# A change to a kernel

A Trainium2 kernel in raw Bass. Each change is traced through the code before it is run; then its result is given, and at the end why.

## The inputs

From the reference program:

~~~python
D_MODEL = 1024
BATCH = 1
SEQ = 512
DEPTH = 1
N_HEADS = 8
HEAD_DIM = 64
ATTN_WIDTH = N_HEADS * HEAD_DIM
KV_RANK = 128
IDX_HEADS = 8
IDX_DIM = 64
TOPK_MAX = 256
Q_BLOCK = 128
CHUNK = 128
GMLP_GROUPS = 4
GMLP_GROUP_DIM = 128
GMLP_WIDTH = GMLP_GROUPS * GMLP_GROUP_DIM
NUM_BUCKETS = 32
MAX_DISTANCE = 128
N_GROUPS = 4
EXPERTS_PER_GROUP = 8
N_EXPERTS = N_GROUPS * EXPERTS_PER_GROUP
TOP_K_INNER = 2
D_FF_EXPERT = 256
EPS = 1e-6
IN_SIZES = (ATTN_WIDTH, KV_RANK, IDX_HEADS * IDX_DIM, IDX_DIM, IDX_HEADS, GMLP_WIDTH, GMLP_WIDTH, D_MODEL, D_MODEL)
IN_COLS = ATTN_WIDTH + KV_RANK + IDX_HEADS * IDX_DIM + IDX_DIM + IDX_HEADS + 2 * GMLP_WIDTH + 2 * D_MODEL
DEPTH_2 = 2
N_HEADS_2 = 16
ATTN_WIDTH_2 = N_HEADS_2 * HEAD_DIM
DILATED_PATTERNS = ((128, 1), (512, 4), (2048, 16))
N_GROUPS_2 = len(DILATED_PATTERNS)
FOX_Q_BLOCK = 128
ROT_DIM = HEAD_DIM // 4
ROPE_THETA = 500000.0
D_FF = -(-8 * D_MODEL // (3 * 256)) * 256
RMS_EPS = 1e-6
NEG_INF = -1e30
def setup_inputs(seed=0):
    out = dict(first_inputs(seed))
    for name, value in second_inputs(seed + 1).items():
        if name != "x":
            out[name + "_2"] = value
    return out
def setup_inputs(seed=0):
    import zlib
    import numpy as np
    out = dict(_drawn_inputs(seed))
    spreads = {}
    factors = {'kv_norm_g': 4.367,
     'ln_v_g': 8.0,
     'ln_v_b': 5.228,
     'b_spatial': 8.0,
     'norm1_g': 3.17,
     'router_expert_b': 2.69,
     'final_norm_g': 4.301,
     'a_norm_2': 8.0,
     'b_norm_2': 6.675,
     'final_norm_2': 7.146,
     'ffn_norm_2': 5.805}
    for name, (base, spread) in spreads.items():
        noise = np.random.default_rng([zlib.crc32(name.encode()), seed]).standard_normal(out[name].shape)
        drawn = base * np.exp(spread * noise) if base else spread * noise
        out[name] = __import__('jax').numpy.asarray(drawn.astype(out[name].dtype))
    for name, factor in factors.items():
        out[name] = (out[name] * factor).astype(out[name].dtype)
    return out
~~~

## The kernel

This version passes the check below. Parts that the changes do not touch are left out, as marked.

~~~python
import concourse.bass as bass
from concourse import mybir
from contextlib import ExitStack
F32 = mybir.dt.float32
F32R = mybir.dt.float32r
I32 = mybir.dt.int32
ALU = mybir.AluOpType
ACT = mybir.ActivationFunctionType
AXX = mybir.AxisListType.X
P = 128
T = 512
NT = T // P
# ... lines 13 to 33 left out
C_IDENT = 0
# ... lines 35 to 60 left out
def two_blocks_kernel(nc, a):
# ... lines 62 to 76 left out
    r12 = small("r12", [P, 2, NT])
# ... lines 78 to 174 left out
    both = at("both", AR + 26.75, [P, NT, NE], F32R)
# ... lines 176 to 186 left out
    w_first = at("w_first", AR + 32, [P, 3, 2048])
    w_ring = [at("w_ring0", AR, [P, 3, 2048]), at("w_ring1", AR + 56, [P, 3, 2048])]
    up_high = at("up_high", 45, [P, 2, KD, 2 * FE], F32R)
    up_low = at("up_low", 77, [P, 2, KD, 2 * FE], F32R)
    xg = at("xg", 29, [R, 2, D])
    xt = at("xt", AR + 24, [P, 2, KD, 2 * R], F32R)
    lower = at("lower", AR + 81, [R, 2 * FE])
    gated = at("gated", AR + 83, [R, 2 * FE])
    sg = at("sg", AR + 85, [R, FE])
    he = at("he", AR + 86, [R, FE])
    het = at("het", AR + 87, [P, 2, R])
    y_out = at("y_out", AR + 88, [R, 2, D])
    y_in = at("y_in", AR, [P, 2, NT, D])
    gw1 = at("gw1", AR + 32, [P, D])
    gw2 = at("gw2", AR + 64, [P, D])
    qk = at("qk", AR, [P, 8, HALF])
    dqT = at("dqT", AR + 16, [P, 4, T])
    dkT = at("dkT", AR + 24, [P, 4, T])
    o_st = at("o_st", AR + 32, [P, NT, HALF])
    dV = at("dV", AR + 64, [P, 2, NT, HALF])
    rot = at("rot", AR + 40, [P, 4, 4, 8, 8])
    dsc = at("dsc", AR + 48, [P, 3, T])
    dPT = at("dPT", AR + 54, [P, 3, T])
    og_b = [at("og_b0", AR + 44, [P, 2, HALF]), at("og_b1", AR + 60, [P, 2, HALF])]
    act_high = at("act_high", AR, [P, 8, T], F32R)
    act_low = at("act_low", AR + 16, [P, 8, T], F32R)
    silu = at("silu", AR + 32, [P, 2, T])
    gu = at("gu", AR + 36, [P, 2, T])
    fqT = [at("fqT0", AR, [P, 2, T]), at("fqT1", AR + 12, [P, 2, T])]
    fkT = [at("fkT0", AR + 4, [P, 2, T]), at("fkT1", AR + 16, [P, 2, T])]
    fV = [at("fV0", AR + 8, [P, NT, QUAD * DH]), at("fV1", AR + 20, [P, NT, QUAD * DH])]
    ncb = [at("ncb0", AR + 24, [P, QUAD, T]), at("ncb1", AR + 32, [P, QUAD, T])]
    o_high = at("o_high", AR + 40, [P, KD, T], F32R)
    o_low = at("o_low", AR + 56, [P, KD, T], F32R)
    fo_tok = at("fo_tok", AR + 72, [P, NT, QUAD * DH])
    fsc = at("fsc", AR + 76, [P, 3, T])
    fPT = at("fPT", AR + 82, [P, 2, T])
    fw_raw = at("fw_raw", AR + 40, [P, KD, 16])
    fw_split = at("fw_split", AR + 40.5, [P, KD, 32], F32R)
    fb = at("fb", AR + 41.5, [P, 16])
    lgT = at("lgT", AR + 86, [32, T])
    fz = at("fz", AR + 93.75, [P, NT, 16])
    fm = at("fm", AR + 94, [P, NT, 16])
    fe = at("fe", AR + 94.25, [P, NT, 16])
    cT = at("cT", AR + 94.75, [16, T])
    d_band = nc.dram_tensor("d_band", [HH, P * BAND], F32, kind="Internal").ap()
    d_rows = nc.dram_tensor("d_rows", [2 * T, D], F32, kind="Internal").ap()
# ... lines 234 to 240 stand in the diff
    TB = bank[4:6]
    SB = bank[6:8]
    S3 = [bank[6], bank[7], bank[2]]
    T3 = [bank[4], bank[5], bank[3]]
    ident = cst[:, C_IDENT:C_IDENT + P]
    ones = cst[:, C_ONES:C_ONES + P]
    def sem(name):
        return ctx.enter_context(nc.semaphore(name))
    tile0_loaded = sem("tile0_loaded")
    tile1_loaded = sem("tile1_loaded")
    tile2_loaded = sem("tile2_loaded")
    tile3_loaded = sem("tile3_loaded")
    ident_loaded = sem("ident_loaded")
    q_high = sem("q_high")
    q_low = sem("q_low")
    cst_loaded = sem("cst_loaded")
    vec_loaded = sem("vec_loaded")
    gcol_loaded = sem("gcol_loaded")
    band_vec_loaded = sem("band_vec_loaded")
    raw0 = sem("raw0")
    raw1 = sem("raw1")
    high_done = sem("high_done")
    low_done = sem("low_done")
    block_used = sem("block_used")
    phase_done = sem("phase_done")
    dve_step = sem("dve_step")
    act_step = sem("act_step")
    nm_squares = sem("nm_squares")
    eps_made = sem("eps_made")
    nm_root = sem("nm_root")
    nm_rows = sem("nm_rows")
    turned = sem("turned")
    turn_high = sem("turn_high")
    turn_free = sem("turn_free")
    relb_wide_done = sem("relb_wide_done")
    band_psum = sem("band_psum")
    band_copied = sem("band_copied")
    band_stored = sem("band_stored")
    toep_loaded = sem("toep_loaded")
    in_out = sem("in_out")
    misc_copied = sem("misc_copied")
    in_evac = sem("in_evac")
    ln_loaded = sem("ln_loaded")
    ck_mean = sem("ck_mean")
    ck_root = sem("ck_root")
    uk_loaded = sem("uk_loaded")
    ix_scores = sem("ix_scores")
# ... lines 288 to 307 left out
    at_copied = sem("at_copied")
    at_out = sem("at_out")
    at_done = sem("at_done")
    x_again = sem("x_again")
    pj_out = sem("pj_out")
    pj_free = sem("pj_free")
    pj_sum = sem("pj_sum")
    pj_high = sem("pj_high")
    pj_low = sem("pj_low")
    wo_out = sem("wo_out")
    wo_free = sem("wo_free")
    rows_stored = sem("rows_stored")
    gains_loaded = sem("gains_loaded")
    rt_loaded = sem("rt_loaded")
    rt_g_made = sem("rt_g_made")
    rt_out = sem("rt_out")
    rt_exp_in = sem("rt_exp_in")
    rt_exp = sem("rt_exp")
    rt_ready = sem("rt_ready")
    rt_counted = sem("rt_counted")
    m_part = sem("m_part")
    rt_slots = sem("rt_slots")
    m_first = sem("m_first")
    m_high = sem("m_high")
    m_low = sem("m_low")
    m_xt_high = sem("m_xt_high")
    m_lower = sem("m_lower")
    m_gated = sem("m_gated")
    rt_tables = sem("rt_tables")
    m_up00 = sem("m_up00")
    m_up01 = sem("m_up01")
    m_up10 = sem("m_up10")
    m_up11 = sem("m_up11")
    m_dn0 = sem("m_dn0")
    m_dn1 = sem("m_dn1")
    m_gath0 = sem("m_gath0")
    m_gath1 = sem("m_gath1")
    m_scat0 = sem("m_scat0")
    m_scat1 = sem("m_scat1")
    m_turned = sem("m_turned")
    m_xt = sem("m_xt")
    m_het = sem("m_het")
    m_gu = sem("m_gu")
    m_silu = sem("m_silu")
    m_he = sem("m_he")
    m_he_turned = sem("m_he_turned")
    m_down = sem("m_down")
    m_y = sem("m_y")
# ... lines 356 to 361 stand in the diff
    dl_rot = sem("dl_rot")
    dl_stored0 = sem("dl_stored0")
    dl_stored1 = sem("dl_stored1")
    dl_ms_stored = sem("dl_ms_stored")
    mg_ms_loaded = sem("mg_ms_loaded")
    mg_a_loaded = sem("mg_a_loaded")
    mg_b_loaded = sem("mg_b_loaded")
    mg_exp_in = sem("mg_exp_in")
    mg_exp = sem("mg_exp")
    mg_scaled = sem("mg_scaled")
    mg_done = sem("mg_done")
    ao_high = sem("ao_high")
    ao_out = sem("ao_out")
    ao_free = sem("ao_free")
    ff_out = sem("ff_out")
    ff_silu = sem("ff_silu")
    ff_mul = sem("ff_mul")
    ff_high = sem("ff_high")
    ff_low = sem("ff_low")
    ff_down_out = sem("ff_down_out")
    ff_down_free = sem("ff_down_free")
    fo_loaded = sem("fo_loaded")
    fo_high = sem("fo_high")
    fo_lowd = sem("fo_lowd")
    fo_logit = sem("fo_logit")
    fo_e_in = sem("fo_e_in")
    fo_l = sem("fo_l")
    qi_high = sem("qi_high")
    fo_f = sem("fo_f")
    fo_c = sem("fo_c")
    fo_row = sem("fo_row")
    fo_ncb0 = sem("fo_ncb0")
    fo_ncb1 = sem("fo_ncb1")
    masks_made = sem("masks_made")
    ix_masked = sem("ix_masked")
    fo_out = sem("fo_out")
    fo_evac = sem("fo_evac")
    bo_out = sem("bo_out")
    bo_free = sem("bo_free")
    out_stored = sem("out_stored")
    raw_loaded = [raw0, raw1]
    tile_loaded = [tile0_loaded, tile1_loaded, tile2_loaded, tile3_loaded]
    fo_ncb = [fo_ncb0, fo_ncb1]
    m_up = [[m_up00, m_up01], [m_up10, m_up11]]
    m_dn = [m_dn0, m_dn1]
    block = ctx.enter_context(nc.Block())
    def shaped(t, slot, k):
        return t[:, slot, :].rearrange("p (k n) -> p k n", k=k)
# ... lines 410 to 441 left out
    AO_FILL += [("last", 0, 0), ("tile", 1), ("last", 1, 0), ("last", 0, 1), ("tile", 2), ("last", 1, 1),
                ("last", 0, 2), ("tile", 3), ("last", 1, 2), ("last", 0, 3), ("last", 1, 3)]
# ... lines 444 to 463 left out
    def _(sp):
# ... lines 465 to 494 left out
        sp.wait_ge(nm_rows, NT)
# ... lines 496 to 555 left out
        for t in range(NT):
            sp.wait_ge(nm_rows, NT + t + 1)
# ... lines 558 to 576 left out
        sp.wait_ge(rt_tables, 1)
        n_less = sp.value_load(trips[0:1, 1:2], min_val=NE // 2 - 1, max_val=TRIPS - 1)
        n_less2 = sp.value_load(trips[0:1, 2:3], min_val=NE // 2 - 2, max_val=TRIPS - 2)
        next_up(3, 1)
        next_up(4, 0)
        sp.wait_ge(m_down, 1)
        sp.dma_start(gw1[:, :], a["final_norm_g"].partition_broadcast(P)).then_inc(gains_loaded, 16)
        with sp.Fori(2, n_less) as i:
            next_down(2 * i - 1, 1)
            next_up(2 * i + 1, 1)
            next_down(2 * i, 0)
            next_up(2 * i + 2, 0)
        next_down(2 * n_less2 + 1, 1)
        next_up(2 * n_less2 + 3, 1)
        next_down(2 * n_less2 + 2, 0)
        next_down(2 * n_less2 + 3, 1)
        sp.wait_ge(xg_free, 1)
        load_wide(B_DIL + 1, a["a_w_in_2"][0], 4, 3 * D * GROUP_ORDER[0])
        sp.wait_ge(phase_done, 3 * 6)
        for piece, cols in enumerate(Y_COLS):
            for k in range(2):
                landed = tile_loaded[k if piece == 0 else piece + 1]
                sp.dma_start(y_in[:, k, :, cols], d_y[k * T:(k + 1) * T, cols].rearrange("(t p) n -> p t n", p=P))\
                  .then_inc(landed, 16)
        def dil_block(v, kind, kh):
            load_wide(B_DIL + (v * 3 + kind) * 2 + kh, a["a_w_in_2"][0], 4 * kh,
                      3 * D * group_of(v) + kind * D + HALF * (v // 3))
        def stored_rows(hf, i):
            sp.wait_ge(dl_stored0, 32 * (2 * hf + i + 1))
            sp.wait_ge(dl_stored1, 32 * (2 * hf + i + 1))
            sp.wait_ge(x_again, 32)
            if hf:
                sp.wait_ge(mg_done, NT)
            for t in range(NT):
                dst = xn[:, t, HALF:D] if i == 0 else og_b[t // 2][:, t % 2, :]
                sp.dma_start(dst, d_o[i, t * P:(t + 1) * P, HALF * hf:HALF * hf + HALF])\
                  .then_inc(mg_a_loaded if i == 0 else mg_b_loaded, 16)
        def stored_sums(hf):
            sp.wait_ge(dl_ms_stored, 64 * (hf + 1))
            if hf:
                sp.wait_ge(mg_done, NT)
            for i in range(2):
                for kind in range(2):
                    sp.dma_start(msm[:, kind, 1 + i, :].rearrange("p (t h) -> p t h", h=HH),
                                 d_ms[hf, i, kind].rearrange("(t p) h -> p t h", p=P)).then_inc(mg_ms_loaded, 16)
        for v in range(6):
            for kind in range(3):
# ... lines 624 to 635 stand in the diff
                    if v % 3 == 2 and kind == 1 and kh == 0:
                        stored_rows(v // 3, 0)
                    if v == 3 and kind == 1 and kh == 0:
                        stored_sums(0)
                        stored_rows(0, 1)
        for half in range(2):
            load_wide(B_AOUT + half, a["a_w_out_2"][0], 0, 512 * half)
        load_wide(B_AOUT + 2, a["a_w_out_2"][0], 4, 0)
        stored_sums(1)
        stored_rows(1, 1)
        load_wide(B_AOUT + 3, a["a_w_out_2"][0], 4, 512)
        w_b = a["b_w_in_2"][0]
        def ffn_loads(l):
            w_gu, w_dn = by_k(a["ffn_w_gu_2"][l]), a["ffn_w_down_2"][l]
            for r, chunks in enumerate(FF_ROUNDS):
                n0 = B_FFN[l] + FF_BLOCK[r]
                with sp.Fori(0, chunks // 2) as i:
                    for c in range(2):
                        slot = (n0 + c) % 2
                        dst = shaped(raw, slot, 8)
                        col = P * (FF_CHUNK[r] + c) + 2 * P * i
                        load(n0 + c + 2 * i, slot, [(dst[:, :, 0:P], w_gu[:, :, bass.ds(col, P)]),
                                                    (dst[:, :, P:2 * P], w_gu[:, :, bass.ds(col + FF, P)])])
                if l == 0 and r == 0:
                    sp.wait_ge(dl_rot, 12)
                    sp.dma_start(fw_raw[:, :, :], by_k(w_b)[:, :, 3 * D:3 * D + 16]).then_inc(fo_loaded, 16)
                    sp.dma_start(fb[:, :], a["b_f_2"][0].partition_broadcast(P)).then_inc(fo_loaded, 16)
                for half in range(2):
                    for i in range(2):
                        n = n0 + chunks + 2 * half + i
                        k0, kn = ffn_part(r, half, i)
                        k0 += FF_CHUNK[r]
                        dst = shaped(raw, n % 2, 4)
                        src = by_k(w_dn)
                        load(n, n % 2, [(dst[:, k:k + kn // 2, :],
                                         src[:, k0 + k:k0 + k + kn // 2, 512 * half:512 * half + 512])
                                        for k in (0, kn // 2)])
        ffn_loads(0)
        def fox_load(r, kind):
            load_tall(B_FOX + 3 * r + kind, w_b, kind * D + 256 * r)
        def decay_rows(r):
            sp.dma_start(ncb[r % 2][:, :, :], d_c[QUAD * r:QUAD * r + QUAD, :].partition_broadcast(P))\
              .then_inc(fo_ncb[r % 2], 16)
        fox_load(0, 0)
        fox_load(0, 1)
        fox_load(0, 2)
# ... lines 682 to 688 stand in the diff
            if r > 1:
                fox_load(r, 0)
                sp.wait_ge(at_max, 96 + 16 * (r - 1))
                decay_rows(r)
            fox_load(r, 1)
            fox_load(r, 2)
        for kh in range(2):
            for half in range(2):
                load_wide(B_BOUT + 2 * kh + half, a["b_w_out_2"][0], 4 * kh, 512 * half)
        ffn_loads(1)
        sp.dma_start(gw2[:, :], a["final_norm_2"].partition_broadcast(P)).then_inc(gains_loaded, 16)
        for t in range(NT):
            sp.wait_ge(nm_rows, 7 * NT + t + 1)
            sp.dma_start(a["out"][0, t * P:(t + 1) * P, :], xn[:, t, :]).then_inc(out_stored, 16)
        sp.wait_ge(out_stored, 16 * NT)
    @block.tensor
    def _(pe):
        def phase_mark():
            pe.drain().then_inc(phase_done, 1)
        def phase_end(k):
            phase_mark()
            pe.wait_ge(phase_done, 3 * k)
        def pass3(out, sta, mov, start, stop):
            pe.matmul(out, sta[0], mov[0], start=start, stop=False)
            pe.matmul(out, sta[0], mov[1], start=False, stop=False)
            return pe.matmul(out, sta[1], mov[0], start=False, stop=stop)
        def narrow(out, split, mov, n, k):
            def high_part():
                return pe.matmul(out, split[:, k, :], mov[0], start=(k == 0), stop=(k == KD - 1))
            def low_part():
                return pe.matmul(out[0:n, :], split[:, k, 0:n], mov[1], start=False, stop=False)
            if k == 0:
                high_part()
                return low_part()
            low_part()
            return high_part()
        def weights(slot, k):
            return shaped(w_high, slot, k), shaped(w_low, slot, k)
        def block_ready(n):
            pe.wait_ge(low_done, n + 1)
        def keep_clock(n, place=SB[1], cols=512):
            for _ in range(n):
                pe.matmul(place[:, 0:cols], ident, cst[:, 0:cols], start=True, stop=True)
        chunk = [0]
        def turn(tiles):
            m = chunk[0]
            chunk[0] += 1
            if m >= 2:
                pe.wait_ge(turn_free, m - 1)
            for t, src in enumerate(tiles):
                last = pe.transpose(TB[m % 2][:, t * P:(t + 1) * P], src, ident)
            last.then_inc(turned, 1)
        def first_turns(rows, ready, clock=True):
# ... lines 742 to 744 left out
            for tiles in (range(NT - 1), range(NT - 1, NT)):
                ready(tiles[-1] + 1)
                for c in range(2):
                    for t in tiles:
                        last = pe.transpose(TB[(chunk[0] + c) % 2][:, t * P:(t + 1) * P],
                                            rows[:, t, c * P:(c + 1) * P], ident)
# ... lines 751 to 755 left out
        def turn_norm(r, product):
            first = chunk[0]
            first_turns(xn, lambda n: pe.wait_ge(nm_rows, NT * r + n), r > 0)
# ... lines 759 to 783 left out
        def tall(n, j0, before=None):
# ... lines 785 to 812 left out
        def bias_row(h):
# ... lines 814 to 817 left out
            pe.matmul(SB[0][:, 0:T], relb_wide[:, h, :], onehot_r[:, 0:T], start=True, stop=True)
            pe.matmul(SB[1][:, 0:P], relb_wide[:, h, :], onehot_r[:, T:BAND], start=True, stop=True)\
# ... lines 820 to 828 left out
        for kh in range(2):
            by_rows(B_V + kh, 4, hh, 4 * kh, 4, G, lambda t: in_free(12 + t), in_out, kh == 0, kh == 1)
# ... lines 831 to 833 left out
        def index_scores(unit):
# ... lines 835 to 838 left out
            out, cols, k = SB[unit % 2], slice(qt * P, (qt + 1) * P), (qt + 1) * P
# ... lines 840 to 884 left out
        for t in range(NT):
            pe.matmul((SB + TB)[t][:, :], ckvT[:, t * P:(t + 1) * P], w_uv[:, :], start=True, stop=True)\
              .then_inc(kv_out, 1)
        def attend(base, tile0, q_, k_, v_, sc_, pt_, mask, steps, each, heads=HH, turns=0):
# ... lines 889 to 901 left out
            def turn_probs(u):
# ... lines 903 to 905 left out
                for kt in range(u // heads + 1):
                    last = pe.transpose(T3[u % deep][:, kt * P:(kt + 1) * P],
                                        sc_[:, u % 3, kt * P:(kt + 1) * P], ident)
# ... lines 909 to 984 left out
        for half in range(2):
            for kh in range(2):
                if half == 0:
                    pe.wait_ge(pj_low, 4 * kh + 4)
# ... lines 989 to 993 left out
                by_rows(B_WOUT + 2 * half + kh, 4, (merged_high[kh], merged_low[kh]), 0, 4, G, wait_free, wo_out,
                        kh == 0, kh == 1)
# ... lines 996 to 1012 left out
        keep_clock(4, TB[0])
        pe.wait_ge(rt_ready, 1)
        for q in range(NT):
            last = pe.matmul(SB[1][0:NE, 0:8], both[:, q, :], ones_r[:, 0:8], start=(q == 0), stop=(q == NT - 1))
        last.then_inc(rt_counted, 1)
        for t in range(NT):
            for q in range(t + 1):
                last = pe.matmul(SB[0][:, t * NE:(t + 1) * NE], ones_r[:, :] if q < t else tris_r[:, :],
# ... lines 1021 to 1026 left out
        keep_clock(2, TB[0])
        pe.wait_ge(rt_ready, 3)
        for c in range(2 * NT):
            last = pe.matmul(SB[0][0:R, 0:SLOTS], row_hot[:, c, :], slot_hot[:, c, :], start=(c == 0), stop=(c == 2 * NT - 1))
        last.then_inc(rt_counted, 1)
        keep_clock(4, TB[0])
# ... lines 1033 to 1037 left out
        def turn_rows(j, b):
            for k in range(KD):
                last = pe.transpose(TB[b][:, k * R:(k + 1) * R], xg[:, b, k * P:(k + 1) * P], ident[0:R, 0:R])
            last.then_inc(m_turned, 1)
        def turn_he():
            for c in range(2):
                last = pe.transpose(SB[0][:, c * R:(c + 1) * R], he[:, c * P:(c + 1) * P], ident[0:R, 0:R])
# ... lines 1045 to 1094 left out
        pe.matmul(SB[1][0:R, 0:R], ident[:, 0:R], ident[:, 0:R], start=True, stop=True)
# ... lines 1096 to 1103 left out
        def project(v, i, between=None):
            kind, q = divmod(i, 4)
            pair, kh = slot_parts(v, q)
            n = B_DIL + (v * 3 + kind) * 2 + kh
# ... lines 1108 to 1110 left out
            for t in (2 * pair, 2 * pair + 1):
                m = 12 * v + 4 * kind + t
                if kh == 0 and v:
                    pe.wait_ge(dl_evac, m - 1)
                elif kh == 0 and kind and m >= 6:
                    pe.wait_ge(dl_evac, m - 5)
                for k in range(4):
                    sta = [tokens(x, 4 * kh + k, t, order_of(v)) for x in hh]
                    last = pass3(bank_of(v, kind, t)[:, :], sta, (wh[:, k, :], wl[:, k, :]),
                                 kh + k == 0, kh == 1 and k == 3)
                if kh == 1:
# ... lines 1122 to 1142 left out
                    turn_some(half)
                project(v, i, middle)
                turn_some(whole)
        def first_four(c):
            if c % 4 == 0:
                block_ready(B_DIL + c // 4)
            wh, wl = weights((B_DIL + c // 4) % 2, 4)
            for t in range(NT):
                last = pass3(bank_of(0, 0, t)[:, :], [tokens(x, c, t, order_of(0)) for x in hh],
                             (wh[:, c % 4, :], wl[:, c % 4, :]), c == 0, c == KD - 1)
                if c == KD - 1:
                    last.then_inc(dl_out, 1)
            if c == 3:
                last.then_inc(block_used, 1)
        ao_steps = [(f, k) for f, n in enumerate(AO_LENGTH) for k in range(n)]
        last_turns = ao_steps.index((AO_FILL.index(("tile", NT - 1)), 0))
        ao_steps.insert(last_turns + 2, ao_steps.pop(last_turns))
        def out_step(f, k):
            what, out = AO_FILL[f], G[2 + f % 2]
            if k == 0 and f >= 2:
                pe.wait_ge(ao_free, f - 1)
            if what[0] == "chunk":
                pe.wait_ge(mg_done, NT)
                c = what[1]
                for t in range(NT):
                    last = pe.transpose(out[:, t * P:(t + 1) * P], xn[:, t, c * P:(c + 1) * P], ident)
            elif what[0] == "tile":
                t = what[1]
                pe.wait_ge(mg_done, NT + t + 1)
                for c in range(4):
                    last = pe.transpose(out[:, c * P:(c + 1) * P], xn[:, t, HALF + c * P:HALF + (c + 1) * P], ident)
            else:
                half, t = what[1:]
                k0 = 0 if what[0] == "first" else 4
                if k == 0:
                    pe.wait_ge(ao_free, 4 if k0 == 0 else AO_FILL.index(("tile", t)) + 1)
                    block_ready(B_AOUT + k0 // 2 + half)
                wh, wl = weights((B_AOUT + k0 // 2 + half) % 2, 4)
                last = pass3(out[:, :], [tokens(x, k0 + k, t, 0) for x in hh], (wh[:, k, :], wl[:, k, :]),
                             k == 0, k == 3)
            if k == AO_LENGTH[f] - 1:
                last.then_inc(ao_out, 1)
        first = chunk[0]
        first_turns(X, lambda n: pe.wait_ge(y_summed, n))
        for c in range(2, KD + 2):
            pe.wait_ge(turn_free, first + c - 1)
            first_four(c - 2)
            if c in (2, 4):
# ... lines 1191 to 1196 stand in the diff
        unit0 = 32
        for v in range(6):
            g = group_of(v)
            hu = 2 if g == 0 else 4
            per_tile = HH // hu
            units = NT * per_tile
            def scores(u):
                if u >= 2:
                    pe.wait_ge(at_read, unit0 - 32 + u)
                for i in range(4):
                    for w in (u, u + 1):
                        t, q = divmod(w, per_tile)
                        keys = ([t, t - 1] if t else [0, 0]) if g == 0 else [t]
                        e, z = divmod(i, len(keys))
                        h = first_head(q, hu) + 2 * e
                        rows = slice(DH * (h % 2), DH * (h % 2) + DH)
                        last = pe.matmul(SB[w % 2][:, i * P:(i + 1) * P], dqT[rows, h // 2, t * P:(t + 1) * P],
                                         dkT[rows, h // 2, keys[z] * P:(keys[z] + 1) * P], start=True, stop=True)
                        if i == 3:
                            last.then_inc(at_scores, 1)
            def turn_probs(u):
                pe.wait_ge(at_prob, unit0 + u + 1)
                if u >= 2:
                    pe.wait_ge(at_copied, unit0 + u - 1)
                for c in range(4):
                    last = pe.transpose(TB[u % 2][:, c * P:(c + 1) * P], dsc[:, u % 3, c * P:(c + 1) * P], ident)
                last.then_inc(at_turned, 1)
            def times_values(u):
                t, q = divmod(u, per_tile)
                pe.wait_ge(at_copied, unit0 + u + 1)
                if q == 0:
                    pe.wait_ge(at_done, NT * (v + 1) + t - 1)
                for e in range(hu):
                    h = first_head(q, hu) + 2 * e
                    keys = ([t, t - 1] if t else [0, 0]) if g == 0 else [t]
                    for z, kt in enumerate(keys):
                        o = (e * len(keys) + z) * P
                        last = pe.matmul(G[t % 2][:, h * DH:(h + 1) * DH], dPT[:, u % 3, o:o + P],
                                         dV[:, v % 2, kt, h * DH:(h + 1) * DH], start=(z == 0), stop=(z == len(keys) - 1))
                if q == per_tile - 1:
                    last.then_inc(at_out, 1)
            def pair(u):
                turn_probs(u)
                turn_probs(u + 1)
                if u + 2 < units:
                    scores(u + 2)
                if u >= 1:
                    times_values(u - 1)
# ... lines 1245 to 1354 left out
        for k in range(KD):
            last = narrow(SB[0][0:32, :], fw_split, [x[:, k, :] for x in hh], 16, k)
# ... lines 1357 to 1388 left out
        for k in range(KD):
            if k == 3:
                pe.wait_ge(fo_high, 2)
                for t in range(NT):
                    last = pe.transpose(SB[1][:, t * 32:(t + 1) * 32], lgT[:, t * P:(t + 1) * P], ident[0:32, 0:32])
# ... lines 1394 to 1396 left out
        for t in range(NT):
            for q in range(t + 1):
                last = pe.matmul(SB[1][0:16, t * P:(t + 1) * P], fz[:, q, :], ones if q < t else cst[:, C_TRI:C_TRI + P],
# ... lines 1400 to 1433 left out
    def _(act):
# ... lines 1435 to 1455 left out
        def second_squares(t):
            act.wait_ge(nm_rows, 2 * NT + t + 1)
# ... lines 1458 to 1464 left out
        def turned_high(dst, scale=None):
# ... lines 1466 to 1469 left out
            act.activation(dst, TB[m % 2][:, :], ACT.Copy, **kw).then_inc(turn_high, 1)
# ... lines 1471 to 1522 left out
        for i in range(4):
            for unit in range(6 * i, 6 * i + 6):
# ... lines 1525 to 1528 left out
                act.activation(sc[:, unit % 2, 0:k], SB[unit % 2][:, 0:k], ACT.Relu).then_inc(ix_relu, 1)
# ... lines 1530 to 1549 left out
        for t in range(NT):
            act.wait_ge(kv_out, 5 + t)
            act.activation(V[:, t, :], (SB + TB)[t][:, :], ACT.Copy).then_inc(kv_copied, 1)
# ... lines 1553 to 1628 left out
        def router_rows(t):
            for g in range(2):
                act.wait_ge(turned, chunk[0] + 1)
                act.activation(x_turn[:, 4 * g:4 * g + 4, t * P:(t + 1) * P],
                               TB[chunk[0] % 2][:, :].rearrange("p (k n) -> p k n", k=4), ACT.Copy)\
# ... lines 1634 to 1643 left out
        def turned_he(j):
            act.wait_ge(m_he_turned, j + 1)
            act.activation(het[:, :, :], SB[0][:, 0:2 * R].rearrange("p (c n) -> p c n", c=2), ACT.Copy)\
# ... lines 1647 to 1655 left out
        def rows_high(j, b):
# ... lines 1657 to 1659 left out
            act.activation(xt[:, b, :, 0:R], TB[b][:, :].rearrange("p (k n) -> p k n", k=KD), ACT.Copy)\
# ... lines 1661 to 1689 left out
        period(2 * n_less2 + 2, 0, n_less2 + 2)
        gate(2 * n_less2 + 2, 0)
        turned_he(2 * n_less2 + 2)
        gate(2 * n_less2 + 3, 1)
        split_high(B_DIL, B_DIL % 2, B_DIL // 2 + 1)
        turned_he(2 * n_less2 + 3)
        root_table()
        phase_mark()
        split_high(B_DIL + 1, (B_DIL + 1) % 2, (B_DIL + 1) // 2 + 1)
        first_after = {2: (0, 1), 3: (2,), 4: (3,)}
        second_after = {4: (0,), 5: (1, 2), 7: (3,)}
        for c in range(KD):
            turned_high(h_high[:, c, :], gg[:, c:c + 1])
            for t in first_after.get(c, ()):
                norm_tile(2 * NT + t, t, y_summed, 2 * NT + t + 1)
            for t in second_after.get(c, ()):
                second_squares(t)
            if c == 6:
                half_read()
                ahead(B_DIL)
        phase_mark()
        phase_mark()
        def empty_pair(v, i):
            kind, q = divmod(i, 4)
            pair, kh = slot_parts(v, q)
            for t in (2 * pair, 2 * pair + 1) if kh else ():
                m = 12 * v + 4 * kind + t
                act.wait_ge(dl_out, m + 1)
                dst = dV[:, v % 2, t, :] if kind == 2 else qk[:, 4 * kind + t, :]
                act.activation(dst, bank_of(v, kind, t)[:, :], ACT.Copy, scale=r12[:, order_of(v), t:t + 1])\
                   .then_inc(dl_evac, 1)
        def next_block(v, i):
            kind, q = divmod(i, 4)
            pair, kh = slot_parts(v, q)
            if pair == 1:
                if kh == 0:
                    half_read()
                ahead(B_DIL + (3 * v + kind) * 2 + kh)
        ao_groups = groups_after(AO_STEPS, AO_ENDS)
        def after_group(f):
            what = AO_FILL[f]
            if what[0] == "chunk":
                act.wait_ge(ao_out, f + 1)
                act.activation(h_high[:, what[1], :], G[2 + f % 2][:, :], ACT.Copy).then_inc(ao_high, 1)
            elif what[0] == "tile":
                act.wait_ge(ao_out, f + 1)
                act.activation(h_high[:, 4:8, what[1] * P:what[1] * P + P],
                               G[2 + f % 2][:, :].rearrange("p (k n) -> p k n", k=4), ACT.Copy).then_inc(ao_high, 1)
# ... lines 1738 to 1744 stand in the diff
        unit0 = 32
        for v in range(6):
            g = group_of(v)
            chunk[0] += 8
            hu = 2 if g == 0 else 4
            w = T // hu
            per_tile = HH // hu
            units = NT * per_tile
            def copy(u):
                act.wait_ge(at_turned, unit0 + u + 1)
                act.activation(dPT[:, u % 3, :], TB[u % 2][:, :], ACT.Copy).then_inc(at_copied, 1)
            sums = msm[:, 1, 0, :] if g == 0 else dms[:, g - 1, 1, :]
            def merge_weights(t):
                act.wait_ge(mg_exp_in, NT * (v // 3) + t + 1)
                act.activation(mw[:, :, :], mw[:, :, :], ACT.Exp).then_inc(mg_exp, 1)
            def unit(u):
                act.wait_ge(at_max, unit0 + u + 1)
                for e in range(hu):
                    col = HH * (u // per_tile) + first_head(u % per_tile, hu) + 2 * e
                    last = act.activation(dsc[:, u % 3, e * w:(e + 1) * w], dsc[:, u % 3, e * w:(e + 1) * w],
                                          ACT.Exp, bias=nmx[:, col:col + 1], accum_out=sums[:, col:col + 1])
                last.then_inc(at_prob, 1)
                if g == 0 and u and u % per_tile == 0:
                    merge_weights(u // per_tile - 1)
                if g == 0 and u == units - 1:
                    merge_weights(NT - 1)
            u = 0
            if v < 5:
                for i in range(9):
                    n = units_after(v)[i]
                    for e in range(n):
                        unit(u + e)
                        if e == 0 and u:
                            copy(u - 1)
                    empty_pair(v + 1, i)
                    if n == 2:
                        copy(u)
                    next_block(v + 1, i)
                    u += n
            for u in range(u, units):
                unit(u)
                if u:
                    copy(u - 1)
                if v == 5:
                    if u == 1:
                        empty_pair(v, 11)
                    if u == 2:
                        next_block(v, 11)
# ... lines 1793 to 1806 left out
            norm_tile(NT * 4 + t, t, ao_free, AO_FILL.index(("last", 1, t)) + 1)
# ... lines 1808 to 1865 left out
        act.activation(lgT[:, :], SB[0][0:32, :], ACT.Copy).then_inc(fo_high, 1)
# ... lines 1867 to 1894 left out
    def _(dve):
# ... lines 1896 to 1913 left out
        def turned_low(dst, high, scale=None):
# ... lines 1915 to 1918 left out
            if scale is None:
                last = sub(dst, TB[m % 2][:, :], high.bitcast(F32))
            else:
                last = dve.scalar_tensor_tensor(out=dst, in0=TB[m % 2][:, :], scalar=scale,
                                                in1=high.bitcast(F32), op0=ALU.mult, op1=ALU.subtract)
            last.then_inc(turn_free, 1)
        def turned_chunk():
# ... lines 1926 to 1928 left out
            return TB[m % 2]
        def norm_tile(q, t, dst, wide=None, turned=False):
# ... lines 1931 to 1943 left out
            last.then_inc(nm_rows, 1)
# ... lines 1945 to 1951 left out
        def bias_row(h):
            dve.wait_ge(band_psum, h + 1)
            dve.tensor_scalar(band[:, h, 0:T], SB[0][:, :], -1.0, None, ALU.mult).then_inc(band_copied, 1)
            dve.tensor_scalar(band[:, h, T:BAND], SB[1][:, 0:P], -1.0, None, ALU.mult).then_inc(band_copied, 1)
# ... lines 1956 to 1962 left out
        dve.tensor_copy(ident_r[:, :], ident)
# ... lines 1964 to 2183 left out
        step(dve.scalar_tensor_tensor(out=more[:, :], in0=SB[1][0:NE, 0:steps_of], scalar=1.0 / R,
# ... lines 2185 to 2199 left out
        step(mul(r2[:, :, :].rearrange("p (k t) e -> p k (t e)", k=2),
                 pick[:, :, :, :].rearrange("p k t e -> p k (t e)"),
                 SB[0][:, 0:NT * NE].unsqueeze(1).broadcast_to([P, 2, NT * NE])))
# ... lines 2203 to 2231 left out
        dve.tensor_scalar(slot_rows[:, :], SB[0][0:R, 0:SLOTS], float(OOB), None, ALU.add).then_inc(rt_slots, 1)
# ... lines 2233 to 2245 left out
        def rows(j, b):
            dve.wait_ge(m_xt_high, j + 1)
            sub(xt[:, b, :, R:2 * R], TB[b][:, :].rearrange("p (k n) -> p k n", k=KD),
# ... lines 2249 to 2323 left out
        def first_rows(t):
            dve.wait_ge(nm_root, 2 * NT + t + 1)
            step(dve.reciprocal(rstd[:, t:t + 1], rms[:, t:t + 1]))
            dve.scalar_tensor_tensor(out=xn[:, t, :], in0=X[:, t, :], scalar=rstd[:, t:t + 1], in1=gw1[:, :],
                                     op0=ALU.mult, op1=ALU.mult).then_inc(nm_rows, 1)
# ... lines 2329 to 2349 left out
        dil_low(4)
        first_rows(1)
        first_rows(2)
        dil_low(5)
        first_rows(3)
        dil_low(6)
        dil_low(7)
        dve.wait_ge(nm_root, 4 * NT)
        step(dve.reciprocal(rstd2[:, :], rms[:, :]))
        mul(r12[:, 0, :], rstd[:, :], rstd2[:, :]).then_inc(nm_rows, NT)
        phase_mark()
        phase_mark()
        stored = [dl_stored0, dl_stored1]
        def rotate(v, kind):
            order = order_of(v)
            dve.wait_ge(dl_evac, 12 * v + 4 * (kind + 1))
            qv = qk[:, 4 * kind:4 * kind + 4, :].rearrange("p a (h d) -> p a h d", h=HH)
            x1, x2 = qv[:, :, :, 0:8], qv[:, :, :, 8:16]
            cos = cst[:, C_COS + 64 * order:C_COS + 64 * order + 32].rearrange("p (a f) -> p a f", f=8)\
                .unsqueeze(2).broadcast_to([P, 4, 8, 8])
            sin = cst[:, C_SIN + 64 * order:C_SIN + 64 * order + 32].rearrange("p (a f) -> p a f", f=8)\
                .unsqueeze(2).broadcast_to([P, 4, 8, 8])
            mul(rot[:, 0], x1, cos)
            mul(rot[:, 1], x2, sin)
            mul(rot[:, 2], x2, cos)
            step(mul(rot[:, 3], x1, sin))
            sub(x1, rot[:, 0], rot[:, 1])
            add(x2, rot[:, 2], rot[:, 3]).then_inc(dl_rot, 1)
            dve.wait_ge(dl_rot, 2 * v + kind + 1)
        ao_groups = groups_after(AO_STEPS, AO_ENDS)
        def after_group(f):
            what, g_ = AO_FILL[f], G[2 + f % 2]
            if what[0] == "chunk":
                dve.wait_ge(ao_high, what[1] + 1)
                sub(h_low[:, what[1], :], g_[:, :], h_high[:, what[1], :].bitcast(F32)).then_inc(ao_free, 1)
            elif what[0] == "tile":
                dve.wait_ge(ao_high, 4 + what[1] + 1)
                part = (slice(0, P), slice(4, 8), slice(what[1] * P, what[1] * P + P))
                sub(h_low[part], g_[:, :].rearrange("p (k n) -> p k n", k=4), h_high[part].bitcast(F32))\
                   .then_inc(ao_free, 1)
            else:
                dve.wait_ge(ao_out, f + 1)
                half, t = what[1:]
                if what[0] == "last":
                    dve.wait_ge(ao_free, AO_FILL.index(("first", half, t)) + 1)
                x = X[:, t, 512 * half:512 * half + 512]
                add(x, g_[:, :], x).then_inc(ao_free, 1)
        def copy_turned():
# ... lines 2398 to 2403 stand in the diff
        dve.wait_ge(x_again, 32)
        unit0 = 32
        for v in range(6):
            g = group_of(v)
            hu = 2 if g == 0 else 4
            w = T // hu
            per_tile = HH // hu
            units = NT * per_tile
            hf = v // 3
            most = msm[:, 0, 0, :] if g == 0 else dms[:, g - 1, 0, :]
            def heads_of(x):
                return x.rearrange("p (h d) -> p h d", h=HH)
            def merge_in(t):
                c = slice(HH * t, HH * t + HH)
                if t == 0:
                    dve.wait_ge(mg_ms_loaded, 64 * (hf + 1))
                    step(dve.tensor_tensor(out=m12[:, :], in0=msm[:, 0, 1, :], in1=msm[:, 0, 2, :], op=ALU.max))
                step(dve.tensor_tensor(out=top[:, :], in0=m12[:, c], in1=msm[:, 0, 0, c], op=ALU.max))
                sub(mw[:, :, :], msm[:, 0, :, c], top[:, :].unsqueeze(1).broadcast_to([P, 3, HH])).then_inc(mg_exp_in, 1)
            def merge_scale(t):
                c = slice(HH * t, HH * t + HH)
                dve.wait_ge(mg_exp, NT * hf + t + 1)
                dve.wait_ge(at_prob, unit0 + per_tile * (t + 1))
                step(mul(ms_w[:, :, :], mw[:, :, :], msm[:, 1, :, c]))
                step(dve.tensor_reduce(out=mtot[:, :], in_=ms_w[:, :, :].rearrange("p g h -> p h g"), axis=AXX,
                                       op=ALU.add))
                step(dve.reciprocal(mtot[:, :], mtot[:, :]))
                step(mul(mw[:, :, :], mw[:, :, :], mtot[:, :].unsqueeze(1).broadcast_to([P, 3, HH])))
                if t == 0:
                    dve.wait_ge(mg_a_loaded, 64 * (hf + 1))
                    dve.wait_ge(mg_b_loaded, 64 * (hf + 1))
                a_, b_ = xn[:, t, HALF:D], og_b[t // 2][:, t % 2, :]
                mul(heads_of(a_), heads_of(a_), mw[:, 1, :].unsqueeze(2).broadcast_to([P, HH, DH]))
                mul(heads_of(b_), heads_of(b_), mw[:, 2, :].unsqueeze(2).broadcast_to([P, HH, DH])).then_inc(mg_scaled, 1)
                dve.wait_ge(mg_scaled, 2 * (NT * hf + t) + 1)
                add(a_, a_, b_).then_inc(mg_scaled, 1)
            def tile_end(t):
                if g == 0:
                    if t < NT - 1 or v < 5:
                        merge_scale(t)
                    a_, b_ = xn[:, t, HALF:D], og_b[t // 2][:, t % 2, :]
                    dve.wait_ge(mg_scaled, 2 * (NT * hf + t) + 2)
                    dve.wait_ge(at_out, NT * (v + 1) + t + 1)
                    mul(heads_of(b_), heads_of(G[t % 2][:, :]),
                        mw[:, 0, :].unsqueeze(2).broadcast_to([P, HH, DH])).then_inc(at_done, 1)
                    dve.wait_ge(at_done, NT * (v + 1) + t + 1)
                    add(xn[:, t, HALF * hf:HALF * hf + HALF], a_, b_).then_inc(mg_done, 1)
                else:
# ... lines 2452 to 2455 left out
            for u in range(units):
# ... lines 2457 to 2465 left out
                dve.scalar_tensor_tensor(out=view, in0=SB[u % 2][:, :].rearrange("p (e w) -> p e w", e=hu),
# ... lines 2467 to 2537 left out
        z = SB[1][:, 0:128].rearrange("p (t h) -> p t h", h=32)
# ... lines 2539 to 2546 left out
        dve.tensor_copy(cT[:, :], SB[1][0:16, :]).then_inc(fo_row, 1)
# ... lines 2548 to 2580 left out
    def _(pool):
# ... lines 2582 to 2594 left out
        def column(i):
            dst, v = vecs[i]
            return pool.dma_start(dst, v.rearrange("(k p) -> p k", p=P), allow_slow_non_contiguous=True)
# ... lines 2598 to 2734 left out
def kernel(**inputs):
# ... lines 2736 to 2740 left out
    for name, value in [(n, inputs[n]) for n in _INPUTS] + list(_tables().items()):
        value = np.ascontiguousarray(value)
        arrays["in_" + name] = value
        a[name] = nc.dram_tensor("in_" + name, value.shape, mybir.dt.from_np(value.dtype),
                                          kind="ExternalInput").ap()
    a["out"] = nc.dram_tensor("out", (1, T, D), F32, kind="ExternalOutput").ap()
# ... lines 2747 to 2749 left out
~~~

## The check

Each version is built for the chip and then run in the instruction-level simulator with its race detector on. The run must end, and the outputs must be finite and agree with the reference within bounds. A version can fail by a data race, a semaphore race, a deadlock, NaN or inf, wrong values, a read of memory that it has not written, or a refusal by the build. The simulator fills memory that was never written with NaN and refuses most reads of bytes that still belong to an earlier tile.

## Change 1, to the kernel above

~~~diff
--- before.py
+++ after.py
@@ -234,7 +234,6 @@
     d_y = nc.dram_tensor("d_y", [2 * T, D], F32, kind="Internal").ap()
     d_o = nc.dram_tensor("d_o", [2, T, D], F32, kind="Internal").ap()
     d_c = nc.dram_tensor("d_c", [16, T], F32, kind="Internal").ap()
-    d_r = nc.dram_tensor("d_r", [T], F32, kind="Internal").ap()
     d_ms = nc.dram_tensor("d_ms", [2, 2, 2, T, HH], F32, kind="Internal").ap()
     bank = [ctx.enter_context(nc.psum_tensor(f"bank{i}", [P, 512], F32)) for i in range(8)]
     G = bank[0:4]
@@ -356,6 +355,8 @@
     m_idx = sem("m_idx")
     y_summed = sem("y_summed")
     xg_free = sem("xg_free")
+    r_turned = sem("r_turned")
+    r_moved = sem("r_moved")
     row_moved = sem("row_moved")
     dl_out = sem("dl_out")
     dl_evac = sem("dl_evac")
@@ -624,12 +625,6 @@
                 for kh in range(2):
                     if v or kind:
                         dil_block(v, kind, kh)
-                    if v == 0 and kind == 1 and kh == 0:
-                        sp.wait_ge(nm_rows, 4 * NT)
-                        sp.dma_start(d_r.rearrange("(t p) -> p t", p=P), r12[:, 0, :],
-                                     allow_slow_non_contiguous=True).then_inc(row_moved, 16)
-                        sp.wait_ge(row_moved, 16)
-                        sp.dma_start(r12[:, 1, :], d_r.rearrange("(p t) -> p t", t=NT)).then_inc(row_moved, 16)
                     if v == 0 and kind == 2 and kh == 0:
                         sp.wait_ge(dl_out, NT)
                         sp.dma_start(X[:, :, :], xn[:, :, :]).then_inc(x_again, 16)
@@ -682,7 +677,7 @@
         fox_load(1, 0)
         sp.wait_ge(fo_row, 1)
         sp.dma_start(d_c, cT[:, :]).then_inc(row_moved, 16)
-        sp.wait_ge(row_moved, 48)
+        sp.wait_ge(row_moved, 16)
         decay_rows(0)
         decay_rows(1)
         for r in range(1, 4):
@@ -1191,6 +1186,10 @@
                 pe.wait_ge(y_summed, 2 * NT if c == 2 else 3 * NT)
             if c < KD:
                 turn([X[:, t, c * P:(c + 1) * P] for t in range(NT)])
+        pe.wait_ge(nm_rows, 4 * NT)
+        for i in range(NT):
+            last = pe.matmul(TB[0][0:P // NT, NT * i:NT * i + NT], ident[:, i:P:NT], r12[:, 0, :], start=True, stop=True)
+        last.then_inc(r_turned, 1)
         for i in range(4, 8):
             project(0, i)
         project_values(0, 8)
@@ -1738,7 +1737,7 @@
             elif what[2] == NT - 1:
                 act.wait_ge(ao_out, f + 1)
                 ahead(B_AOUT + (0 if what[0] == "first" else 2) + what[1])
-        act.wait_ge(row_moved, 32)
+        act.wait_ge(r_moved, NT)
         for i in range(2, 12):
             empty_pair(0, i)
             next_block(0, i)
@@ -2398,6 +2397,9 @@
             for kind, m in QK_TURNS:
                 src = turned_chunk()
                 dve.tensor_copy([dqT, dkT][kind][:, m, :], src[:, :]).then_inc(turn_free, 1)
+        dve.wait_ge(r_turned, 1)
+        for t in range(NT):
+            dve.tensor_copy(r12[P // NT * t:P // NT * (t + 1), 1, :], TB[0][0:P // NT, t:NT * NT:NT]).then_inc(r_moved, 1)
         rotate(0, 0)
         rotate(0, 1)
         copy_turned()
~~~

### Trace

1. The diff, hunk by hunk.
   - DRAM tensor `d_r` goes.
   - Semaphores `r_turned` and `r_moved` come in.
   - SP loses the two-DMA bounce of `r12[:, 0, :]` into `r12[:, 1, :]`, and with it waits on `nm_rows` 16 and `row_moved` 16.
   - SP's wait before `decay_rows(0)` goes from 48 to 16 on `row_moved`.
   - PE gains a wait on `nm_rows` 16 and four matmuls into `TB[0]` (bank 4), partitions 0-31, columns 0-15.
   - ACT waits on `r_moved` 4 instead of `row_moved` 32.
   - DVE gains a wait on `r_turned` 1 and four copies from `TB[0]` to `r12[:, 1, :]`.

2. Index arithmetic. The old path stored `r12[p,0,t]` at address 128t+p and read address 4p'+t' into `r12[p',1,t']`. For p' = 32t+j and t' = i the address is 128t+4j+i, so `r12[32t+j,1,i]` must be `r12[4j+i,0,t]`. The new matmul i takes `ident[:, i:P:NT]`, 32 columns with column j = i+4j. Its product is out[j, 4i+t] = `r12[4j+i,0,t]`. Copy t reads `TB[0][0:32, t:16:4]`, where column i is 4i+t, and writes partitions 32t..32t+31.
   - First: t=0, j=0, i=0 reads column 0 and gives `r12[0,0,0]`.
   - Middle: t=1, j=5, i=2 reads column 9 and gives `r12[22,0,1]`, old address 150 = 4·37+2. It matches.
   - Last: t=3, j=31, i=3 reads column 15 and gives `r12[127,0,3]`, address 511. It matches.

3. Legality. Both matmul operands are F32 in SBUF starting at partition 0, K=128, M=32, N=4, with output in one bank. Each has `start=True`. By the Trainium skill's PSUM page, that clears written bits of the bank and quadrant but not data, so columns 0-3 survive matmuls 1 to 3. Nothing accumulates. Each copy has one PSUM input at quadrant 0 and a 4-byte SBUF output at partition 0, 32, 64 or 96, with shapes [32,4] on both sides. Multiplication by 1 and sums of zeros keep values well inside the bounds.

4. Is `r12[:, 0, :]` written before PE reads it? DVE's `mul(r12[:, 0, :], ...).then_inc(nm_rows, NT)` comes after four `first_rows`, which bring `nm_rows` from 8 to 12. The mul makes 16, and PE's `nm_rows` wait is for 16. No other increment can make the last four, since the next norm's rows need later PE work. This closes.

5. Is bank 4 free when the matmuls write it? Eight chunks of `X` go through TB. The loop's last trip, c = 9, has `pe.wait_ge(turn_free, first + 8)`. For these chunks, every `turn_free` increment sits on the DVE subtraction that reads the bank last, after ACT's `turn_high`. Both TB banks are empty.

6. Does a later PE write hit bank 4 while DVE is still reading it? The next `turn` with m = chunk waits only for `turn_free` m-1, which is already met, and the new copies do not increment `turn_free`. So that semaphore gives no protection. However, the next turns are of rotated q and k. ACT fills `qk` after `r_moved` 4, and `rotate` follows the copies on DVE. A transpose of valid `qk` therefore depends on data produced after all four copies. The PE wait line itself is left out, but `QK_TURNS` data reaches PE only through that path.

7. Could `project(0, 4..7)` use bank 4? `bank_of` is left out. The guard `m >= 6` with `dl_evac` m-5 indicates six banks for v = 0. During `project_values(0, 8)` the q and k turns use TB beside projections m = 8..11. A ring containing TB would collide with those turns, so the six fit G plus SB. This rests on inference from printed waits.

8. Removed waits on SP. The next SP action with reach is `dma_start(X, xn)` after `dl_out` 4, formerly also behind `nm_rows` 16. Are the `xn` writes finished? `dl_out` 4 comes from `first_four(7)`, after `turn_free` first+8, which DVE's `dil_low(7)` gives. In DVE order that follows `first_rows(3)`. The Trainium skill calls the VectorE queue strict FIFO. It also warns that its drain makes no same-engine read-after-write safe, but here the consumer waits on an increment by a later DVE instruction. The kernel relies on the same thing in `merge_scale`, where one increment on the second `mul` covers the first. That covers the `xn` writes and the reads of `X`; PE's own turns of `X` precede its `dl_out` increment.

9. ACT's accesses across the same DMA. `norm_tile` reads of `X` precede `nm_root`, for which `first_rows` waits. `second_squares(3)` may still run when `dl_out` reaches 4. It works on `xn`, which the DMA only reads. Could its scratch output be `X`? Its lines are left out, but `second_squares(0)` runs after c = 4 while PE may still be turning chunk 6 of `X`, so scratch in `X` would already race in the passing version. The question closes on that.

10. Cycle check. PE waits for `nm_rows` 16, which needs `nm_root` 16 from ACT. ACT's part before its own new wait needs `turned`, `y_summed`, `nm_rows` 12, `raw_loaded` and block work that PE did in `first_four`, and neither `r_turned` nor `r_moved`. DVE increments `nm_rows` before waiting for `r_turned`. ACT waits for `r_moved` 4, made by four DVE increments. PE's `dl_evac` waits in `project` come after `r_turned`. The graph has no cycle.

11. ACT's read of `r12[:, 0, :]` follows mul, PE, DVE and ACT in turn, so both orders are covered by `r_moved`. The `qk` writes over `y_in` remain behind the same chain.

12. `row_moved`: the old total was 32+16 = 48. Now only `d_c` increments it, giving 16, so the wait for 16 still means the whole store has landed. Two more semaphores come on top of roughly 150; the core has 256, of which some are reserved.

13. Weighing. The mapping is exact, operands are legal and no cycle appears. The riskiest new access is DVE's read of `TB[0]` against PE's later turns, closed by the dependence of `qk` on `act.wait_ge(r_moved, NT)`. The next is the SP copy of `xn`, closed by `turn_free` first+8. What remains open is the unseen `bank_of`. The forecast is a pass.

Verdict before the run: it passes the check (chance of passing: 86 in 100).

### Result

The version passed the check. It also gave the right result on a Trainium2 chip.

## Why change 1 passed

A near version failed with a data race:

~~~text
PsumBankConflict: PSUM bank conflict (core 0): DVE READ(bank7) and the earlier PE WRITE(bank7) both use PSUM bank 7, partitions 0-31, and nothing orders them: the earlier instruction is PE instruction #2971 and engine DVE is only synchronized with PE instructions through #2953.
Prior Instruction I-3502 :  PE Matmult out=[dt.float32@bank7_set:[[512, 128], [1, 512]]] in=[dt.float32r@w_high_88_set+2560:[[4096, 128], [1, 512]], dt.float32r@h_low_91_set+513:[[4096, 128], [4, 128]]] start_tensor_calc=False stop_tensor_calc=False tile_size=(128, 128) tile_position=(0, 0) 
[cut]
~~~

From that version to this one:

~~~diff
--- before.py
+++ after.py
@@ -1189,5 +1189,5 @@
         pe.wait_ge(nm_rows, 4 * NT)
         for i in range(NT):
-            last = pe.matmul(SB[1][0:P // NT, NT * i:NT * i + NT], ident[:, i:P:NT], r12[:, 0, :], start=True, stop=True)
+            last = pe.matmul(TB[0][0:P // NT, NT * i:NT * i + NT], ident[:, i:P:NT], r12[:, 0, :], start=True, stop=True)
         last.then_inc(r_turned, 1)
         for i in range(4, 8):
@@ -2400,5 +2400,5 @@
         dve.wait_ge(r_turned, 1)
         for t in range(NT):
-            dve.tensor_copy(r12[P // NT * t:P // NT * (t + 1), 1, :], SB[1][0:P // NT, t:NT * NT:NT]).then_inc(r_moved, 1)
+            dve.tensor_copy(r12[P // NT * t:P // NT * (t + 1), 1, :], TB[0][0:P // NT, t:NT * NT:NT]).then_inc(r_moved, 1)
         rotate(0, 0)
         rotate(0, 1)
~~~

The risk is DVE reading the four small products while PE, released by nothing on `r_moved`, runs on into `project(0, i)`. In `project`, for v = 0, a tile's first half (kh = 0) waits on `dl_evac` only if `kind and m >= 6`, so tiles m = 4 and 5 start with no printed wait on an evacuation.

The near version put the products in `SB[1]`, bank 7. The message's prior matmul reads `h_low` at offset 513 with step 4. With 512 elements per chunk that is k = 1, t = 1, hence m = 5. PE is known through #2953, likely the last small matmul. Twelve matmuls for m = 4 plus six for m = 5 give #2971, the third matmul of k = 1. So `project` overwrote bank 7 while DVE could still be reading it.

This version uses `TB[0][0:P // NT, ...]`, bank 4. The guard's distance, m - 5 at m = 6, fits a six-bank ring without TB. PE's next use of TB, as far as the printed lines show, is turning q and k, and valid `qk` follows `act.wait_ge(r_moved, NT)`. Before the products, `pe.wait_ge(turn_free, first + c - 1)` at c = 9 has emptied TB.

The deciding rule, from the message and the skill's PSUM page, is that two engines on one bank and quadrant must be ordered.

The trace in hindsight. The forecast was right. Steps 5, 6 and 7 decided it: bank 4 is empty before, off the projection ring, and written next only behind `r_moved`. The recount agrees for addresses 150 and 511, `nm_rows` 8 to 12 to 16, `turn_free` first+8, and `row_moved` 48 to 16. Step 7 rested on the unprinted `bank_of`, and the near message supports it by placing m = 5 in bank 7. Step 6 rested on the unprinted wait before the q and k turns, and step 9 on the unprinted scratch of `second_squares`. The passing runs found no fault in either. Step 7 named the unguarded ring's range but did not note that tiles 4 and 5 have no evacuation wait, which is what makes bank 7 unsafe.

To carry over. When a small PSUM product is slipped between existing matmul phases, list the next PE writer of the chosen bank and find the wait that puts it after the product's reader. A bank that is free before the product may still be overwritten by a first-trip tile that has no wait.
